# A change to a kernel

A Trainium2 kernel in raw Bass. Each change is traced through the code before it is run; then its result is given, and at the end why.

## The inputs

From the reference program:

~~~python
D_MODEL = 2048
BATCH = 1
SEQ = 256
DEPTH = 1
HEAD_DIM = 128
SB_HEADS = 6
SB_BLOCK = 128
DIL_GROUPS = ((128, 1), (512, 4), (2048, 16))
DIL_HEADS_PER_GROUP = 2
DIL_HEADS = DIL_HEADS_PER_GROUP * len(DIL_GROUPS)
GLA_HEADS = 4
GLA_DK = 128
GLA_DV = 256
GLA_GATE_RANK = 16
GLA_GATE_TAU = 16.0
GLA_CHUNK = 64
N_BRANCH = 3
D_FF = -(-8 * D_MODEL // (3 * 256)) * 256
N_MOD = 6
EPS = 1e-6
SB_W = SB_HEADS * HEAD_DIM
DIL_W = DIL_HEADS * HEAD_DIM
DIL_OUT_W = DIL_HEADS_PER_GROUP * HEAD_DIM
GLA_QK_W = GLA_HEADS * GLA_DK
GLA_V_W = GLA_HEADS * GLA_DV
IN_SPLITS = (SB_W, SB_W, SB_W, DIL_W, DIL_W, DIL_W, GLA_QK_W, GLA_QK_W, GLA_V_W, GLA_V_W, GLA_GATE_RANK, N_BRANCH * D_MODEL)
IN_WIDTH = sum(IN_SPLITS)
D_MIX = D_MODEL
ATT_HEADS = (D_MIX // 2) // HEAD_DIM
D_ATT = ATT_HEADS * HEAD_DIM
D_RNN = D_MIX - D_ATT
RNN_BLOCKS = 8
RNN_BLOCK = D_RNN // RNN_BLOCKS
CONV_WIDTH = 4
LRU_C = 8.0
Q_BLOCK = 128
COL_Q = 0
COL_K = COL_Q + D_ATT
COL_V = COL_K + D_ATT
def setup_inputs(seed=0):
    out = dict(first_inputs(seed))
    for name, value in second_inputs(seed + 1).items():
        if name != "x":
            out[name + "_2"] = value
    return out
def setup_inputs(seed=0):
    import zlib
    import numpy as np
    out = dict(_drawn_inputs(seed))
    spreads = {}
    factors = {'norm2_gain': 3.123,
     'sb_q_gain': 8.0,
     'sb_k_gain': 8.0,
     'dil_q_gain': 8.0,
     'dil_k_gain': 8.0,
     'b_gla_a': 8.0,
     'gla_out_gain': 8.0,
     'q_norm_2': 6.019,
     'k_norm_2': 8.0,
     'b_rec_gate_2': 8.0,
     'b_in_gate_2': 7.652,
     'ffn_norm_2': 3.129,
     'ple_norm_2': 8.0}
    for name, (base, spread) in spreads.items():
        noise = np.random.default_rng([zlib.crc32(name.encode()), seed]).standard_normal(out[name].shape)
        drawn = base * np.exp(spread * noise) if base else spread * noise
        out[name] = __import__('jax').numpy.asarray(drawn.astype(out[name].dtype))
    for name, factor in factors.items():
        out[name] = (out[name] * factor).astype(out[name].dtype)
    return out
~~~

## The kernel

This version passes the check below. Parts that the changes do not touch are left out, as marked.

~~~python
import concourse.bass as bass
from concourse import mybir
from contextlib import ExitStack
import numpy as np
F32 = mybir.dt.float32
F32R = mybir.dt.float32r
I32 = mybir.dt.int32
ACT = mybir.ActivationFunctionType
ALU = mybir.AluOpType
AX = mybir.AxisListType
P = 128
D = 2048
TB = 2
# ... lines 14 to 16 left out
DH = 128
QSCALE = DH ** -0.5
SB_HEADS, DIL_SLOTS, DIL_GROUPS, GLA_HEADS, FOX_HEADS = 6, 2, 3, 4, 8
DILATION = (1, 4, 16)
DV = 256
# ... lines 22 to 26 left out
HID = 256
# ... lines 28 to 37 left out
C_ID, C_U, C_STRICT, C_STRICTNEG, C_CAUSNEG, C_TRI, C_R, C_GMASK, C_DIL = 0, 128, 256, 384, 512, 640, 768, 1152, 1216
# ... lines 39 to 43 left out
C_ALL = C_MOE + M_ALL
# ... lines 45 to 84 left out
def program(nc, I, out):
    ctx = ExitStack()
    with ctx:
# ... lines 88 to 90 left out
        def S(name):
            if name not in sems:
                sems[name] = ctx.enter_context(nc.semaphore(name))
            return sems[name]
# ... lines 95 to 104 left out
        big = sb("big", [P, TB * PROJ1])
        def pair_tile(t):
            pair = raw[:, t % 8 - t % 2:t % 8 - t % 2 + 2].rearrange("p h a (b n) -> p h (a b) n", n=HID)
            return pair[:, :, 2 * (t % 2):2 * (t % 2) + 2].rearrange("p h k n -> p k h n")
        def over_heads(name, chunk, shape):
            return nc.alloc_sbuf_tensor_at(name, shape, F32, offset=bhi_at + 4 * chunk * TB * P)
# ... lines 111 to 113 left out
        ones = sb("ones", [P, 2 * P])
# ... lines 115 to 118 left out
        stat = sb("stat", [P, 64])
# ... lines 120 to 124 left out
        bank = [ctx.enter_context(nc.psum_tensor(f"bank{i}", [P, COLS], F32)) for i in range(8)]
        xf = xres[:].rearrange("p b n -> p (b n)")
        def region(base, off, n):
            return base[:, off:off + n]
# ... lines 129 to 140 left out
            def step(self, ins):
                ins.then_inc(self.sem, 1)
                self.n += 1
                self.eng.wait_ge(self.sem, self.n)
# ... lines 145 to 216 left out
        BR_TILES = (3, 1, 4)
# ... lines 218 to 229 left out
        GL_DECAY, GL_HEADS, GL_SCORES, GL_CHUNKS, GL_NORM, GL_OUT = 72, 80, 89, 97, 105, 110
# ... lines 231 to 255 left out
        RX, Q, K, V, RG = 3072, 0, 1024, 2048, 4096
# ... lines 257 to 267 left out
        def dil_step(u, i=0):
            return DIL_FIRST + 2 * (3 * u + i)
# ... lines 270 to 273 left out
        def _(sp):
# ... lines 275 to 288 left out
            sp.dma_start(ident[:], I["consts"][:, C_ID:C_ID + P]).then_inc(S("stored"), 16)
# ... lines 290 to 292 left out
            rows = [(0, 0, "b_ada", 96), (1, 0, "norm1_gain", 16), (1, 16, "norm2_gain", 16), (1, 32, "mix_norm_2", 16),
# ... lines 294 to 309 left out
            for part in range(1, ADA_PARTS):
                seen = 0
# ... lines 312 to 321 left out
            heads = [br_v[i][:, 2 * s:2 * s + 2, 0:COLS] for i in range(3) for s in range(BR_TILES[i])]
            for k, (is_product, j) in enumerate(FIRST_ORDER):
                load(t_branch + k, (gates + heads)[j] if is_product else ada_src(j, 7))
# ... lines 325 to 388 left out
        proj1 = big[:].rearrange("p (b n) -> p b n", b=TB)
# ... lines 390 to 400 left out
        w8, wlarge = (region(big, at, 16).rearrange("p (b n) -> p b n", b=TB) for at in (1792, 1808))
        wslot = region(big, 1824, 24).rearrange("p (j n) -> p j n", j=3)
        ghi, glo = over_big("ghi", 3072, [P, DC, 384]), over_big("glo", 9216, [P, DC, 384])
# ... lines 404 to 410 stand in the diff
        by_chunk = lambda v, n: v.rearrange("p (k n) -> p k n", n=n)
# ... lines 412 to 421 stand in the diff
                pool.dma_start(dst, src).then_inc(S(name), 16)
            fetch("x_landed", xres[:], I["x"].rearrange("(b p) n -> p b n", p=P))
            pool.wait_ge(S("norm_xn"), 2)
            fetch("x_landed", gain_ffn2[:].rearrange("p (g r) -> p g r", g=4), I["ffn_norm_2"].rearrange("(g p r) -> p g r", g=4, r=4))
            fetch("side1_landed", side1, w_in_v[:, :, A_COL:A_COL + 16])
            fetch("sbc_landed", region(xf, X_SBC, 3 * P), I["consts"][:, C_U:C_U + 3 * P])
            pool.wait_ge(S("sb_out"), SB_HEADS)
            for j in range(2):
# ... lines 430 to 438 stand in the diff
            fetch("side2_landed", side2, w_in2_v[:, :, PROJ2_QKV:PROJ2_QKV + F_COLS])
            fetch("side2_landed", forget_bias[:], I["b_forget_2"].rearrange("(a n) -> a n", a=1))
            fetch("foxc_landed", region(big, F_CAUS, 2 * P), I["consts"][:, C_CAUSNEG:C_CAUSNEG + 2 * P])
            pool.wait_ge(S("x_done"), 12)
            fetch("wrec_landed", r_w[0], I["w_rec_gate_2"].rearrange("k p n -> p k n"))
            fetch("wrec_landed", r_w[1], I["w_in_gate_2"].rearrange("k p n -> p k n"))
            pool.wait_ge(S("rnn_lo"), 2)
            pool.wait_ge(S("att_out"), DIL_SLOTS + FOX_HEADS)
            for g in range(4):
                for at, name in ((0, "w_router_group_2"), (4, "w_router_expert_2")):
                    n = 4 if at == 0 else N_EXPERTS
                    fetch("route_landed", route[:, 4 * g:4 * g + 4, at:at + n],
                          I[name].rearrange("(g p r) n -> p g r n", g=4, r=4)[:, g])
            fetch("table_landed", table, I["consts"][:, C_MOE:C_MOE + M_ALL])
            pool.wait_ge(moe_pe, PE_TOKENS + 1)
            pool.wait_ge(moe_dve, DVE_WSLOT)
            fetch("p_landed", p_rows, I["p_2"].rearrange("(b p) n -> p b n", p=P))
        vrows = region(big, 0, 3 * P)
        acc = region(big, 1024, 4 * COLS).rearrange("p (r n) -> p r n", r=2)
        acc1, acc0, acc2 = over_heads("acc1", 8, [P, 2 * COLS])[:], over_heads("acc0", 28, [P, 2 * COLS])[:], \
            region(xf, 256, 2 * COLS)
# ... lines 460 to 484 left out
        rows = gl_a16
        rstd, square_sums = rows[:, 0:2], rows[:, 16:24]
# ... lines 487 to 500 left out
        def chunk_cols(key, k):
            if "apart" in NORMS[key]:
                return slice(k // 4 * COLS + k % 4, (k // 4 + 1) * COLS, 4)
            return slice(k * P, (k + 1) * P)
# ... lines 505 to 508 left out
        def att_cols(kind, h):
            if kind == "sb":
                return proj1, h * DH, 768 + h * DH, 1536 + h * DH
            if kind == "dil":
                return proj1, 2304 + h * DH, 3072 + h * DH, 3840 + h * DH
# ... lines 514 to 519 left out
        ATT = {
            "dil": dict(units=DIL_SLOTS, per=DIL_GROUPS, head=lambda u, i: i * 2 + u, qkt=region(xf, X_QKT, 1024),
                        logit=region(xf, X_L2, 2304), pt=region(xf, X_PT, 768), dst=6),
# ... lines 523 to 529 left out
        qkt_sb = region(xf, X_QKT, 1024).rearrange("p (r i n) -> p r i n", r=2, i=2)
        l_sb = region(xf, X_L, 768).rearrange("p (r n) -> p r n", r=2)
        z_sb = region(xf, X_ZS, 768).rearrange("p (r n) -> p r n", r=2)
        u_tri, strict, strictneg = (region(xf, X_SBC + i * P, P) for i in range(3))
        negones = region(xf, X_SBC + 3 * P, P)
        negtri = region(xf, X_SBC + 4 * P, P)
        SQ1 = region(xf, 256, 3072).rearrange("p (r n) -> p r n", r=2)
        SQ2 = [proj2[:, b, RG:RG + 1024].rearrange("p (i n) -> p i n", i=2) for b in range(TB)]
        def qk_half(b, half):
            qk = proj2[:, b, 0:2048].rearrange("p (i n) -> p i n", i=2)
            return qk[:, :, half * COLS:(half + 1) * COLS]
        f_logit = stat[:, 48:64].rearrange("p (b n) -> p b n", b=TB)
        A0, A1 = proj1[:, 0, 0:4608], proj1[:, 1, 0:4608]
# ... lines 543 to 559 stand in the diff
        r_a = region(big, T2, 2048).rearrange("p (k n) -> p k n", k=RNN_CHUNKS)
        r_r, r_xc = (over_heads(name, at, [P, RNN_CHUNKS, TB * P]) for name, at in (("rnn_r", 0), ("rnn_xc", 8)))
        r_i, r_g = (over_heads(name, at, [P, RNN_CHUNKS, TB * P]) for name, at in (("rnn_i", 16), ("rnn_g", 24)))
        r_v = [by_chunk(proj2[:, b, RG:RG + 1024], TB * P) for b in range(TB)]
        r_m = [by_chunk(proj2[:, b, RX:RX + 1024], TB * P) for b in range(TB)]
        r_rg = r_m
        RNN_HALVES = (slice(0, 4), slice(4, 8))
# ... lines 567 to 576 left out
        def _(pe):
            mm = nc.tensor.matmul
            def products(t, r, parts, banks, first, last, slot=None, toks=(slice(0, P), slice(P, 2 * P))):
                pe.wait_ge(lo_ready, r * 8 + (t + 1))
                s = (t if slot is None else slot) % 4
                for c, (shi, slo, kc) in enumerate(parts):
                    for T, at in zip(toks, banks):
                        o = bank[at][:]
                        st, en = first and c == 0, last and c == len(parts) - 1
                        mm(o, shi[:, kc, T], whi[:, s, c], start=st, stop=False)
                        mm(o, shi[:, kc, T], wlo[:, s, c], start=False, stop=False)
                        ins = mm(o, slo[:, kc, T], whi[:, s, c], start=False, stop=en)
# ... lines 589 to 612 left out
            def gate_broadcast(key, quarters, diags):
                pe.wait_ge(S("gate_gd"), diags)
                for q in quarters:
                    if q >= 2:
                        pe.wait_ge(S("gate_bc"), 4 * (GATE_NO[key] - 1) + q - 1)
                    mm(bank[6 + q % 2][:], ones[:, 0:P], gate_dg[key][:, q * COLS:(q + 1) * COLS], start=True, stop=True)\
                        .then_inc(S("gate_gb"), 1)
            def normed(key, chunks=DC):
                pe.wait_ge(S("norm_lo"), 8 * NORMS[key]["no"] + chunks // 2)
            def side_products(n, no, chunks=range(DC)):
# ... lines 623 to 625 left out
                for k in chunks:
# ... lines 627 to 629 left out
                if DC - 1 in chunks:
                    ins.then_inc(S("side_mm"), 1)
            def side_flip(n, no, bias=None):
# ... lines 633 to 636 left out
                if bias is not None:
                    ins = mm(bank[7][:, TB * n:(TB + 1) * n], ones[0:1, 0:P], bias, start=True, stop=True)
# ... lines 639 to 666 left out
            for part in range(1, ADA_PARTS):
                seen = 0
                for i, is_product in enumerate(PART_ORDER):
                    if is_product:
                        pe.wait_ge(S("norm_lo"), 2 * part - 1 + seen % 2)
# ... lines 672 to 680 left out
            def sb_pe(p):
                for h in range(SB_HEADS):
# ... lines 683 to 685 left out
                    Z, C, O, sp_, W = bank[5], bank[6], bank[7], l_sb[:, h % 2], z_sb[:, h % 2]
# ... lines 687 to 709 left out
                    elif at == 7:
# ... lines 711 to 714 left out
                        mm(O[:, 0:P], proj1[:, 0, v:v + DH], W[:, 0:P], start=True, stop=True)
                        mm(O[:, P:256], proj1[:, 0, v:v + DH], W[:, P:256], start=True, stop=False)
                        mm(O[:, P:256], proj1[:, 1, v:v + DH], W[:, 256:384], start=False, stop=True)\
                            .then_inc(S("sb_o"), 1)
            def dil_pe(p):
                a = ATT["dil"]
                for n in range(DIL_SLOTS * DIL_GROUPS):
                    u, i = divmod(n, DIL_GROUPS)
                    at, past = p - dil_step(u, i), p - dil_step(u) - i
                    src, qcol, kcol, v = att_cols("dil", a["head"](u, i))
                    Z, T, O = bank[5], a["pt"][:, n % 2], bank[7]
# ... lines 726 to 743 left out
                    if past == 12:
# ... lines 745 to 748 left out
                        mm(O[:, 0:P], src[:, 0, v:v + DH], T[:, 0:P], start=(i == 0), stop=False, skip_group_check=True)
                        mm(O[:, P:256], src[:, 0, v:v + DH], T[:, P:256], start=False, stop=False, skip_group_check=True)
                        mm(O[:, P:256], src[:, 1, v:v + DH], T[:, 256:384], start=False, stop=(i == DIL_GROUPS - 1),
                           skip_group_check=True).then_inc(S("att_O"), 1)
                    if past == 11:
# ... lines 754 to 756 left out
                        L = a["logit"][:, u % 2, i]
# ... lines 758 to 760 left out
            def gla_pe(p):
                R = region(xf, G_R, 384)
                if p == GL_DECAY:
                    pe.wait_ge(S("glac_landed"), 48)
# ... lines 765 to 767 left out
                    ins.then_inc(S("gl_aT"), 1)
                for b in range(TB):
                    if p == GL_DECAY + 1 + 2 * b:
# ... lines 771 to 778 stand in the diff
                        mm(bank[5 + b][:], R[:, 256:384], gl_ls[:, b, :], start=True, stop=True).then_inc(S("gl_lc"), 1)
                for h in range(GLA_HEADS):
                    if p == GL_HEADS + 2 * h:
# ... lines 782 to 787 left out
                        for i, col in enumerate((4608 + h * P, 5120 + h * P)):
                            for b in range(TB):
                                nc.tensor.transpose(bank[4][:, i * 256 + b * P:i * 256 + (b + 1) * P],
                                                    proj1[:, b, col:col + P], ident[:])
                        for b in range(TB):
                            ins = mm(bank[7][:, b * 256:(b + 1) * 256], gl_ls[:, b, h * P:(h + 1) * P], R[:, 0:256],
                                     start=True, stop=True)
                        ins.then_inc(S("gl_cum"), 1)
# ... lines 796 to 831 stand in the diff
                        if k >= 3:
                            pe.wait_ge(S("gl_h"), k - 2)
                        for b in range(TB):
                            ins = nc.tensor.transpose(bank[4 + k % 3][:, b * P:(b + 1) * P], gl_og[:, b, k * P:(k + 1) * P],
# ... lines 836 to 838 left out
            for p in range(STEPS):
                if p < GATE_STEP:
                    q, k, tiles, base, n = p // 8, p % 8, 8, 0, n_proj1 + p // 8
                    shi, slo, pair = ahi, alo, 2 * (q % 2)
                else:
                    part, k, tiles = first_part(p)
                    n, pair = n_branch + part, 2 * (part % 2)
# ... lines 846 to 851 left out
                products(step_tile(p), 0, [(shi, slo, base + 2 * k), (shi, slo, base + 2 * k + 1)], (pair, pair + 1),
# ... lines 853 to 858 left out
                if p < GATE_STEP and p % 32 == 31:
# ... lines 860 to 862 left out
                    if p == 95:
                        pe.wait_ge(S("gl_qkm"), GLA_HEADS)
# ... lines 865 to 926 left out
            mm(bank[3][:, 0:TB * P], ones[:, 0:P], scale_dg, start=True, stop=True).then_inc(S("gate_gb"), 1)
# ... lines 928 to 964 left out
            def block2_tile(p):
                if p < OUT2_STEP:
                    q, s = p // 8, p % 8
                    n, shi, slo, first, last = n_proj2 + q, ahi, alo, s == 0, s == 7
                    pair = 2 * (q % 2)
                    if q == 0:
                        normed("n3", 2 * s + 2)
                else:
                    g, s = OUT2_ORDER[p - OUT2_STEP]
                    n, shi, slo, first, last, pair = n_out2 + g, bhi, blo, s == 0, s == 7, 2 * (g % 2)
# ... lines 975 to 981 left out
            def fox_pe(p):
# ... lines 983 to 989 left out
                if p == 35:
# ... lines 991 to 993 left out
                    C = bank[4][0:C_ROWS, 0:256]
# ... lines 995 to 997 left out
                for h in range(FOX_HEADS):
                    at, n = p - FOX_STEP[h], 6 + h
                    src, qcol, kcol, v = att_cols("fox", h)
                    Z, T, O, L = bank[5], a["pt"][:, h % 2], bank[7], a["logit"][:, h % 2, 0]
# ... lines 1002 to 1011 left out
                    elif at == 2:
                        pe.wait_ge(S("att_qkt"), 2 * (n + 1))
                        pe.wait_ge(S("fox_ck"), h + 1)
# ... lines 1015 to 1122 left out
            def moe_scatter(rnd, g):
# ... lines 1124 to 1127 left out
                for b in range(TB):
                    tok = token_of[:, rnd - 1, b * P:(b + 1) * P]
# ... lines 1130 to 1202 left out
        def _(act):
            A = nc.scalar.activation
            chain = Chain(act, "act_chain")
            def split_item(t, r, u, ru):
                act.wait_ge(landed[t % 8], r * 16 + 16 * (t // 8 + 1))
                act.wait_ge(tile_used, ru * 8 + (u + 1))
                A(whi[:, u % 4], raw[:, t % 8], ACT.Copy).then_inc(hi_ready, 1)
            def split_hi(t, r, up=False):
# ... lines 1211 to 1214 left out
                A(whi[:, t % 4], raw[:, t % 8], ACT.Copy).then_inc(hi_ready, 1)
            def split_moe(t, r):
# ... lines 1217 to 1219 left out
                A(whi[:, t % 4].rearrange("p k (h n) -> p k h n", h=2),
                  pair_tile(t), ACT.Copy).then_inc(hi_ready, 1)
            def gemm_split(t0):
                return lambda k, g, par: split_hi(t0 + k, g)
            def side_hi(src, n, name, count):
                act.wait_ge(S(name), count)
                A(side_parts(n)[0], src, ACT.Copy).then_inc(S("side_hi"), 1)
# ... lines 1227 to 1249 left out
            def late_root(key):
                act.wait_ge(S("norm_var"), NORMS[key]["stats"] + 1)
                A(rows[:, 4:6], rows[:, 2:4], ACT.Sqrt).then_inc(S("norm_std"), 1)
# ... lines 1253 to 1273 left out
            def gate_broadcast(key, quarters=range(4)):
                for q in quarters:
                    act.wait_ge(S("gate_gb"), 4 * (GATE_NO[key] - 1) + q + 1)
                    A(gate_bc[key][:, q * COLS:(q + 1) * COLS], bank[6 + q % 2][:], ACT.Copy).then_inc(S("gate_bc"), 1)
            def side_turn(no, n):
                act.wait_ge(S("side_mm"), no)
                A(side_t[no][0:n, :], bank[6][0:n, 0:256], ACT.Copy).then_inc(S("side_t"), 1)
# ... lines 1281 to 1284 left out
            A(rows[:, 8:9], ones[:, 0:1], ACT.Sqrt)
# ... lines 1286 to 1290 left out
            for k in range(DC):
                act.wait_ge(S("norm_T"), k + 1)
                A(xnt[:, k], bank[4 + k % 4][:, 0:256], ACT.Copy).then_inc(S("norm_h"), 1)
# ... lines 1294 to 1301 left out
            def proj_evac(proj, t0):
                def ev(g, par):
                    act.wait_ge(tile_used, g * 8 + (t0 - T_ADA + 8 + 4))
                    A(proj[:, 0, bass.ds(g * COLS, COLS)], bank[2 * par][:], ACT.Copy).then_inc(evac_act, 1)
                return ev
            def qk_norm_act(p, first, no, col):
                at = p - first
                if at in (0, 1):
                    last = group_of(col + 1535)
                    act.wait_ge(evac_dve if at else evac_act, last + 3)
                    A(SQ1[:, at], proj1[:, at, col:col + 1536], ACT.Square).then_inc(S("qk_sq"), 1)
# ... lines 1313 to 1315 left out
            def sb_act(p):
                for h in range(SB_HEADS):
                    at = p - sb_step(h)
                    Z, L, ZS = bank[5][:, 0:384], l_sb[:, h % 2], z_sb[:, h % 2]
                    if at == 2:
# ... lines 1321 to 1324 left out
                        A(ZS, Z, ACT.Copy).then_inc(S("sb_zs"), 1)
# ... lines 1326 to 1332 left out
                    elif at == 7:
                        act.wait_ge(S("sb_o"), h + 1)
                        A(bhi[:, h, :], bank[7][:, 0:256], ACT.Copy).then_inc(S("sb_ohi"), 1)
            def dil_act(p):
                a = ATT["dil"]
                for n in range(DIL_SLOTS * DIL_GROUPS):
                    u, i = divmod(n, DIL_GROUPS)
                    past = p - dil_step(u)
                    if past == 8 and i == 0:
                        act.wait_ge(S("att_max"), u + 1)
                        L = a["logit"][:, u % 2]
                        for qb, cols in ((0, slice(0, P)), (1, slice(P, 384))):
# ... lines 1345 to 1347 left out
                    elif past == 11 + i:
# ... lines 1349 to 1351 left out
                        A(a["pt"][:, n % 2], bank[6][:, 0:384], ACT.Copy).then_inc(S("att_pt"), 1)
                    if past == 14 and i == 0:
                        act.wait_ge(S("att_O"), DIL_GROUPS * (u + 1))
                        A(bhi[:, a["dst"] + u, :], bank[7][:, 0:256], ACT.Copy).then_inc(S("att_ohi"), 1)
# ... lines 1356 to 1362 stand in the diff
                        chain.step(A(gl_tmp[:, b], bank[5 + b][:], ACT.Abs))
                        chain.step(A(gl_tmp[:, b], gl_tmp[:, b], ACT.Exp, scale=-1.0))
                        A(gl_tmp[:, b], gl_tmp[:, b], ACT.Ln, bias=1.0).then_inc(S("gl_ln"), 1)
                    if p == GL_DECAY + 5 + 2 * b:
                        act.wait_ge(S("gl_lc"), b + 1)
                        A(gl_kd[:, b], bank[5 + b][:], ACT.Exp).then_inc(S("gl_elc"), 1)
                for h in range(GLA_HEADS):
                    if p == GL_HEADS + 2 * h:
# ... lines 1371 to 1373 left out
                        C = bank[7][:].rearrange("p (b e n) -> p b e n", b=TB, e=2)
                        E = gl_ex[:, h % 2].rearrange("p e (b n) -> p b e n", b=TB)
                        for e in range(2):
                            A(E[:, :, e], C[:, :, e], ACT.Exp)
# ... lines 1378 to 1393 stand in the diff
                    act.wait_ge(S("gl_var"), 1)
                    A(gl_ss, gl_ss, ACT.Sqrt).then_inc(S("gl_std"), 1)
                if GL_OUT <= p < GL_OUT + 4:
# ... lines 1397 to 1415 left out
            def step_work(p):
                if p < GATE_STEP and p % 8 == 7:
                    q = p // 8
                    act.wait_ge(tile_used, u_proj1 + p + 1 + 4)
                    A(proj1[:, 0, (LEAD + q) * COLS:(LEAD + q + 1) * COLS], bank[2 * (q % 2)][:], ACT.Copy)\
# ... lines 1421 to 1423 left out
                if p == 0:
                    act.wait_ge(S("side_mm"), 1)
                    A(side_t[1][0:16, :], bank[6][0:16, 0:256], ACT.Copy).then_inc(S("side_t"), 1)
                if p == 2:
                    act.wait_ge(S("side_done"), 1)
                    A(gl_a16[:], bank[7][:, 0:32], ACT.Copy)
# ... lines 1430 to 1436 left out
            def lead_evac(c):
                act.wait_ge(tile_used, 18 + 2 * c + 2 + 4)
                A(proj1[:, 0, c * COLS:(c + 1) * COLS], bank[2 * c][:], ACT.Copy).then_inc(evac_act, 1)
# ... lines 1440 to 1445 left out
            for part in range(1, ADA_PARTS):
                seen = 0
                for i, is_product in enumerate(PART_ORDER):
                    if is_product:
                        split_item(lead_tile(part, i), 0, 6 * (part - 1) + seen, 0)
                        seen += 1
# ... lines 1452 to 1524 left out
            def hidden_rounds(t0, n0, parts, rnd, prefix, q0, up0, follow, after=None):
# ... lines 1526 to 1538 left out
                def seen(g):
# ... lines 1540 to 1572 left out
            def fox_act(p):
                a = ATT["fox"]
                if p == 26:
                    act.wait_ge(S("side_mm"), 2)
                    A(side_t[2][0:8, :], bank[6][0:8, 0:256], ACT.Copy).then_inc(S("side_t"), 1)
# ... lines 1578 to 1583 left out
                if p == 35:
                    act.wait_ge(S("fox_c"), 1)
                    A(fox_cq[0:8], bank[4][0:8, 0:256], ACT.Copy).then_inc(S("fox_crow"), 1)
                    A(fox_cx[32:40], bank[4][32:40, 0:256], ACT.Copy).then_inc(S("fox_crow"), 1)
                for h in range(FOX_HEADS):
                    at, n, u = p - FOX_STEP[h], 6 + h, DIL_SLOTS + h
                    L = a["logit"][:, h % 2, 0]
                    if at == 0:
# ... lines 1592 to 1594 left out
                        A(fox_ck[:, h % 2], fox_cx, ACT.Identity, scale=fox_sel[:, h:h + 1]).then_inc(S("fox_ck"), 1)
# ... lines 1596 to 1601 left out
                    elif at == 5:
# ... lines 1603 to 1605 left out
                        A(a["pt"][:, h % 2], bank[6][:, 0:384], ACT.Copy).then_inc(S("att_pt"), 1)
                    elif at == 6:
                        act.wait_ge(S("att_O"), n + 1)
                        act.wait_ge(S("rnn_scan"), 2)
                        A(bhi[:, h, :], bank[7][:, 0:256], ACT.Copy).then_inc(S("att_ohi"), 1)
            def rnn_act(p):
                e1 = stat[:, 8:16]
                for k in range(RNN_CHUNKS):
                    if p == RX_STEP[k]:
                        act.wait_ge(S("rnn_T"), k + 1)
                        A(r_xp[:, k, 3:259], bank[4 + k % 2][:, 0:256], ACT.Copy).then_inc(S("rnn_copied"), 1)
# ... lines 1617 to 1623 left out
                for i in range(2):
# ... lines 1625 to 1645 left out
                    if p == RNN_GELU[i] + 3:
                        act.wait_ge(S("rnn_out"), i + 1)
                        A(bhi[:, 8 + 4 * i:12 + 4 * i, :], r_g[:, RNN_HALVES[i]], ACT.Copy).then_inc(S("rnn_hi"), 1)
                for j in range(4):
                    if p == RG_STEP[j]:
                        act.wait_ge(S("rnn_T"), RNN_CHUNKS + j + 1)
                        A(r_rg[j // 2][:, 2 * (j % 2):2 * (j % 2) + 2],
                          bank[4 + j % 2][:].rearrange("p (c n) -> p c n", c=2), ACT.Copy).then_inc(S("rnn_copied"), 1)
# ... lines 1654 to 1705 left out
            def moe_out_hi(rnd, g):
# ... lines 1707 to 1710 left out
                A(y_hi, bank[2 * (g % 2)][:], ACT.Copy).then_inc(evac_act, 1)
# ... lines 1712 to 1714 left out
            def moe_round(rnd, follow):
# ... lines 1716 to 1724 left out
                def hidden_hi(g, par):
                    act.wait_ge(S("hidT"), g + (FFN_PARTS + 8 * rnd + 1))
                    A(bhi[:, bass.ds(g * 2, 2), 0:nb * P],
                      bank[4][:].rearrange("p (c n) -> p c n", c=2)[:, :, 0:nb * P], ACT.Copy).then_inc(S("hhi"), 1)
# ... lines 1729 to 1731 left out
                for i in range(4, 36):
# ... lines 1733 to 1736 left out
                    if rnd == 0 and i == 6:
                        act.wait_ge(moe_pe, PE_TOKENS)
                        for j in range(2):
                            A(token_of[:, j], bank[6][:, j * 256:(j + 1) * 256], ACT.Copy).then_inc(moe_act, 1)
# ... lines 1741 to 1751 left out
            for i in range(4, 4 * 9 + 4):
# ... lines 1753 to 1757 left out
                if i == 7:
                    act.wait_ge(S("p_T"), 1)
                    A(bhi[:, 0:2, :], bank[6][:].rearrange("p (c n) -> p c n", c=2), ACT.Copy).then_inc(S("p_hi"), 1)
# ... lines 1761 to 1775 left out
        def _(dve):
# ... lines 1777 to 1805 left out
            def late_mean(key):
                dve.wait_ge(S("norm_ss"), NORMS[key]["ss"] + 8)
                step(V.reduce_sum(rstd, square_sums.rearrange("p (b g) -> p b g", b=TB), AX.X))
                V.tensor_scalar(rows[:, 2:4], rstd, 1.0 / D, EPS, ALU.mult, ALU.add).then_inc(S("norm_var"), 1)
            def late_scale(key):
                dve.wait_ge(S("norm_std"), NORMS[key]["stats"] + 1)
                V.reciprocal(rstd, rows[:, 4:6]).then_inc(S("x_scale"), 1)
# ... lines 1813 to 1837 left out
            V.memset(ones[:], 1.0).then_inc(S("ones_set"), 1)
# ... lines 1839 to 1896 left out
            def qk_norm_dve(p, first, no, col, gain):
# ... lines 1898 to 1910 left out
                if at in (4, 5):
                    b = at - 4
                    dve.wait_ge(evac_act if b == 0 else evac_dve, group_of(col + 1535) + 3)
                    v = proj1[:, b, col:col + 1536].rearrange("p (h n) -> p h n", n=DH)
                    step(V.tensor_tensor(v, v, stat[:, 16 + 12 * b:28 + 12 * b].rearrange("p (h a) -> p h a", a=1)
                                         .to_broadcast([P, 12, DH]), ALU.mult))
                if at == 5:
                    V.tensor_scalar(vec[:, gain:gain + 1], vec[:, gain:gain + 1], QSCALE, None, ALU.mult)\
# ... lines 1919 to 1927 left out
            def sb_dve(p):
                for h in range(SB_HEADS):
                    at = p - sb_step(h)
                    L, ZS = l_sb[:, h % 2], z_sb[:, h % 2]
# ... lines 1932 to 1948 left out
            def dil_dve(p):
                a = ATT["dil"]
                for n in range(DIL_SLOTS * DIL_GROUPS):
                    u, i = divmod(n, DIL_GROUPS)
                    at, past = p - dil_step(u, i), p - dil_step(u)
# ... lines 1954 to 1972 left out
                        step(V.tensor_scalar(L[:, :, 0:P], L[:, :, 0:P], stat[:, 12 + j:13 + j], None, ALU.mult))
                        V.tensor_scalar(L[:, :, P:384], L[:, :, P:384], stat[:, 13 + j:14 + j], None, ALU.mult)\
                            .then_inc(S("att_P"), 1)
# ... lines 1976 to 1981 stand in the diff
                        V.scalar_tensor_tensor(gl_ls[:, b], bank[5 + b][:], 0.0, gl_tmp[:, b], ALU.min, ALU.subtract)\
                            .then_inc(S("gl_ls"), 1)
# ... lines 1984 to 2015 stand in the diff
                        dve.wait_ge(S("gl_sq"), b + 1)
                        step(V.reduce_sum(gl_ss[:, 4 * b:4 * b + 4], gl_sq[:, b].rearrange("p (h n) -> p h n", n=DV), AX.X))
                    V.tensor_scalar(gl_ss, gl_ss, 1.0 / DV, EPS, ALU.mult, ALU.add).then_inc(S("gl_var"), 1)
                for b in range(TB):
                    if p == GL_NORM + 3 + b:
# ... lines 2021 to 2024 left out
                        for h in range(GLA_HEADS):
                            o = gl_og[:, b, h * DV:(h + 1) * DV]
                            col = 6656 + h * DV
                            ins = V.scalar_tensor_tensor(o, o, gl_ss[:, 4 * b + h:4 * b + h + 1],
                                                         proj1[:, b, col:col + DV], ALU.mult, ALU.mult)
# ... lines 2030 to 2049 left out
            def first_evac(p):
# ... lines 2051 to 2057 left out
                else:
                    dve.wait_ge(tile_used, u_proj1 + p + 1 + 4)
                    weighted(part - 3, 2 * (part % 2), slice(0, COLS), n)
            def step_work(p):
                if p < GATE_STEP and p % 8 == 7:
                    q = p // 8
                    dve.wait_ge(tile_used, u_proj1 + p + 1 + 4)
                    V.tensor_copy(proj1[:, 1, (LEAD + q) * COLS:(LEAD + q + 1) * COLS], bank[2 * (q % 2) + 1][:])\
# ... lines 2066 to 2083 left out
            def lead_evac(c):
                dve.wait_ge(tile_used, 18 + 2 * c + 2 + 4)
                V.tensor_copy(proj1[:, 1, c * COLS:(c + 1) * COLS], bank[2 * c + 1][:]).then_inc(evac_dve, 1)
# ... lines 2087 to 2093 left out
            for part in range(1, ADA_PARTS):
                seen = 0
                for i, is_product in enumerate(PART_ORDER):
                    t = lead_tile(part, i)
                    if is_product:
                        split_item(t, 0, 6 * (part - 1) + seen, 0)
# ... lines 2100 to 2616 left out
def kernel(**inputs):
# ... lines 2618 to 2621 left out
    for name in INPUTS:
# ... lines 2623 to 2625 left out
        aps[name] = nc.dram_tensor("in_" + name, a.shape, F32, kind="ExternalInput").ap()
    arrays["in_consts"] = shape_constants()
    aps["consts"] = nc.dram_tensor("in_consts", (P, C_ALL), F32, kind="ExternalInput").ap()
# ... lines 2629 to 2632 left out
~~~

## The check

Each version is built for the chip and then run in the instruction-level simulator with its race detector on. The run must end, and the outputs must be finite and agree with the reference within bounds. A version can fail by a data race, a semaphore race, a deadlock, NaN or inf, wrong values, a read of memory that it has not written, or a refusal by the build. The simulator fills memory that was never written with NaN and refuses most reads of bytes that still belong to an earlier tile.

## Change 1, to the kernel above

~~~diff
--- before.py
+++ after.py
@@ -404,7 +404,7 @@
         x_hi, x_lo = (t[:].rearrange("p (b k) a -> p b (k a)", b=TB) for t in (bhi, blo))
         y_hi, y_lo = (t[:, DC - 2:DC, :].rearrange("p k n -> p (k n)") for t in (ahi, alo))
         dil_mask = [proj1[:, j, 0:3 * 384].rearrange("p (h n) -> p h n", h=3) for j in range(2)]
-        G_R, G_MASK, G_W, G_B, G_AT, G_OG = 0, 384, 448, 960, 1472, 1728
+        G_R, G_W, G_AT, G_OG, G_BIAS_ROW = 0, 448, 1472, 1728, 32
         F_QKT, F_L, F_PT, F_CQ, F_CX, F_CK, F_FP, F_SEL, F_CAUS, F_U = (
             T2, T2 + 1024, T2 + 1792, T2 + 2560, T2 + 2816, T2 + 3072, T2 + 3584, T2 + 3664, T2 + 4736, T2 + 4864)
         side_t = {1: over_heads("side_t1", 24, [P, TB * P]), 2: region(big, T2 + 4064, 256), 3: region(big, 5376, 256)}
@@ -412,10 +412,10 @@
         r_w = [by_chunk(proj2[:, b, RG:RG + 1024], P) for b in range(TB)]
         C_ROWS, N2_SPLIT = 40, 8 * 2 + 8
         p_rows = region(big, 2560, 512).rearrange("p (b n) -> p b n", b=TB)
-        fox_cq, fox_cx = big[0:C_ROWS, F_CQ:F_CQ + 256], big[0:C_ROWS, F_CX:F_CX + 256]
-        fox_ck = big[0:C_ROWS, F_CK:F_CK + 512].rearrange("p (r n) -> p r n", r=2)
+        fox_cq, fox_cx = region(big, F_CQ, 256), region(big, F_CX, 256)
+        fox_ck = region(big, F_CK, 512).rearrange("p (r n) -> p r n", r=2)
         fox_f = region(big, F_FP, TB * C_ROWS).rearrange("p (b n) -> p b n", b=TB)
-        fox_sel = big[0:C_ROWS, F_SEL:F_SEL + 8]
+        fox_sel = region(big, F_SEL, 8)
         @block.gpsimd
         def _(pool):
             def fetch(name, dst, src):
@@ -430,9 +430,10 @@
                 at = C_DIL + j * 3 * 384
                 fetch("dmask_landed", proj1[:, j, 0:3 * 384], I["consts"][:, at:at + 3 * 384])
             pool.wait_ge(S("att_out"), DIL_SLOTS)
-            fetch("glac_landed", region(xf, G_R, 448), I["consts"][:, C_R:C_R + 448])
+            fetch("glac_landed", region(xf, G_R, 384), I["consts"][:, C_R:C_R + 384])
+            pool.wait_ge(S("gl_zero"), 1)
             fetch("glac_landed", xf[0:16, G_W:G_W + 512], I["w_gla_a"])
-            fetch("glac_landed", xf[0:1, G_B:G_B + 512], I["b_gla_a"].rearrange("(a n) -> a n", a=1))
+            fetch("glac_landed", xf[G_BIAS_ROW:G_BIAS_ROW + 1, G_W:G_W + 512], I["b_gla_a"].rearrange("(a n) -> a n", a=1))
             pool.wait_ge(S("mod_done"), 13)
             fetch("x_back", xres[:], I["x"].rearrange("(b p) n -> p b n", p=P))
             pool.wait_ge(S("norm_lo"), N2_SPLIT)
@@ -543,17 +544,19 @@
         gl_ls = A0[:, 0:1024].rearrange("p (b n) -> p b n", b=TB)
         gl_qm = A0[:, 1024:2048].rearrange("p (h n) -> p h n", h=4)
         gl_km = A0[:, 2048:3072].rearrange("p (h n) -> p h n", h=4)
-        gl_qc = A0[:, 3072:4096].rearrange("p (h n) -> p h n", h=4)
-        gl_sc = A0[:, 4096:4608].rearrange("p (s n) -> p s n", s=8)
+        gl_kdp = A0[:, 3072:4608].rearrange("p (c n) -> p c n", c=3)
+        gl_sc = A1[:, 0:1024].rearrange("p (b n) -> p b n", b=TB)
+        gl_qcp = A1[:, 1024:3072].rearrange("p (h c n) -> p h c n", h=4, c=4)
         gl_kd = over_heads("gl_kd", 12, [P, TB, 512])
-        gl_st = over_heads("gl_st", 24, [P, 4, DV])
+        gl_st = [over_heads("gl_st", 24, [P, 4, DV])[:], A0[:, 0:1024].rearrange("p (h n) -> p h n", h=4)]
+        gl_half = stat[:, 56:58]
         gl_ex = A1[:, 3072:4608].rearrange("p (r e n) -> p r e n", r=2, e=3)
         gl_og = region(xf, G_OG, 2048).rearrange("p (b n) -> p b n", b=TB)
         gl_tmp = region(xf, G_OG, 1024).rearrange("p (b n) -> p b n", b=TB)
         gl_a = gl_a16[:].rearrange("p (b n) -> p b n", b=TB)
         gl_sq = A0[:, 0:2048].rearrange("p (b n) -> p b n", b=TB)
         gl_htmp = A0[:, 2048:3072].rearrange("p (r n) -> p r n", r=4)
-        gl_at = xf[0:16, G_AT:G_AT + 256]
+        gl_at = region(xf, G_AT, 256)
         gl_el = stat[:, 32:48].rearrange("p (h c) -> p h c", h=4)
         gl_ss = stat[:, 48:56]
         r_xp = region(big, T2, 2080).rearrange("p (k n) -> p k n", k=RNN_CHUNKS)
@@ -771,8 +774,7 @@
                         pe.wait_ge(S("gl_at"), 1)
                         pe.wait_ge(S("att_log"), 6)
                         pe.wait_ge(S("att_pt"), 6)
-                        mm(bank[5 + b][:], gl_at[:, b * P:(b + 1) * P], xf[0:16, G_W:G_W + 512], start=True, stop=False)
-                        mm(bank[5 + b][:], ones[0:1, 0:P], xf[0:1, G_B:G_B + 512], start=False, stop=True)\
+                        mm(bank[5 + b][:], gl_at[:, b * P:(b + 1) * P], region(xf, G_W, 512), start=True, stop=True)\
                             .then_inc(S("gl_alin"), 1)
                     if p == GL_DECAY + 5 + 2 * b:
                         pe.wait_ge(S("gl_ls"), b + 1)
@@ -796,36 +798,37 @@
                 if p == GL_SCORES:
                     pe.wait_ge(S("gl_elc"), 2)
                     pe.wait_ge(S("gl_qkm"), GLA_HEADS)
-                    for h in range(GLA_HEADS):
-                        for c in range(4):
-                            b, rows = c // 2, slice(64 * (c % 2), 64 * (c % 2) + 64)
-                            tok = slice(c * 64, (c + 1) * 64)
-                            ins = mm(bank[5][rows, (h * 2 + b) * 64:(h * 2 + b + 1) * 64], gl_km[:, h, tok],
-                                     gl_qm[:, h, tok], start=True, stop=True)
-                    ins.then_inc(S("gl_sT"), 1)
+                    for b in range(TB):
+                        tok = slice(b * P, (b + 1) * P)
+                        for h in range(GLA_HEADS):
+                            ins = mm(bank[5 + b][:, h * P:(h + 1) * P], gl_km[:, h, tok], gl_qm[:, h, tok],
+                                     start=True, stop=True)
+                        ins.then_inc(S("gl_sT"), 1)
                 if GL_CHUNKS <= p < GL_CHUNKS + 8:
                     c, pair = divmod(p - GL_CHUNKS, 2)
-                    b, rows = c // 2, slice(64 * (c % 2), 64 * (c % 2) + 64)
-                    tok = slice(c * 64, (c + 1) * 64)
+                    b, heads = c // 2, (2 * pair, 2 * pair + 1)
+                    value = lambda h: proj1[:, b, 5632 + h * DV:5632 + (h + 1) * DV]
                     if p == GL_CHUNKS:
-                        pe.wait_ge(S("gl_sc"), 1)
-                        pe.wait_ge(S("gl_kd"), 2)
+                        pe.wait_ge(S("gl_sc"), 2)
+                        pe.wait_ge(S("gl_kd"), 3)
                         pe.wait_ge(S("gl_ex"), 8)
                         pe.wait_ge(S("mod_done"), 9)
                         evacuated(12)
                     else:
-                        pe.wait_ge(S("gl_og"), 4 * c + 2 * pair)
                         pe.wait_ge(S("gl_state"), min(12, 4 * c + 2 * pair))
-                    for h in (2 * pair, 2 * pair + 1):
-                        v = 5632 + h * DV
-                        O = bank[4 + h % 2][rows, 0:DV]
-                        ins = mm(O, gl_sc[rows, h * 2 + b, :], proj1[rows, b, v:v + DV], start=True, stop=(c == 0))
-                        if c > 0:
-                            ins = mm(O, gl_qc[:, h, tok], gl_st[:, h], start=False, stop=True)
-                        if c < 3:
-                            ins = mm(bank[6 + h % 2][:, 0:DV], gl_kd[rows, b, h * P:(h + 1) * P], proj1[rows, b, v:v + DV],
-                                     start=True, stop=True)
-                        ins.then_inc(S("gl_o"), 1)
+                    if c < 3:
+                        for h in heads:
+                            mm(bank[6 + h % 2][:, 0:DV], gl_kdp[:, c, h * P:(h + 1) * P], value(h), start=True, stop=True)\
+                                .then_inc(S("gl_u"), 1)
+                    if c % 2 == 1:
+                        if 4 * b + 2 * pair > 0:
+                            pe.wait_ge(S("gl_og"), 4 * b + 2 * pair)
+                        for h in heads:
+                            O = bank[4 + h % 2][:, 0:DV]
+                            if b == 1:
+                                mm(O, gl_qcp[:, h, 2], gl_st[1][:, h], start=True, stop=False)
+                            mm(O, gl_qcp[:, h, c], gl_st[0][:, h], start=(b == 0), stop=False)
+                            mm(O, gl_sc[:, b, h * P:(h + 1) * P], value(h), start=False, stop=True).then_inc(S("gl_o"), 1)
                 if GL_OUT <= p < GL_OUT + 4:
                     for k in (2 * (p - GL_OUT), 2 * (p - GL_OUT) + 1):
                         pe.wait_ge(S("gl_fin"), 1)
@@ -1356,7 +1359,8 @@
             def gla_act(p):
                 if p == GL_DECAY:
                     act.wait_ge(S("gl_aT"), 1)
-                    A(gl_at, bank[4][0:16, 0:256], ACT.Copy).then_inc(S("gl_at"), 1)
+                    act.wait_ge(S("gl_zero"), 1)
+                    A(gl_at[0:16], bank[4][0:16, 0:256], ACT.Copy).then_inc(S("gl_at"), 1)
                 for b in range(TB):
                     if p == GL_DECAY + 1 + 2 * b:
                         act.wait_ge(S("gl_alin"), b + 1)
@@ -1378,16 +1382,16 @@
                         A(E[:, :, 2], C[:, :, 1], ACT.Exp, scale=-1.0).then_inc(S("gl_ex"), 2)
                 if GL_CHUNKS <= p < GL_CHUNKS + 8:
                     c, pair = divmod(p - GL_CHUNKS, 2)
-                    b, rows = c // 2, slice(64 * (c % 2), 64 * (c % 2) + 64)
-                    for h in (2 * pair, 2 * pair + 1):
-                        act.wait_ge(S("gl_o"), 4 * c + h + 1)
-                        A(gl_og[rows, b, h * DV:(h + 1) * DV], bank[4 + h % 2][rows, 0:DV], ACT.Copy).then_inc(S("gl_og"), 1)
+                    b = c // 2
+                    for h in (2 * pair, 2 * pair + 1) if c % 2 == 1 else ():
+                        act.wait_ge(S("gl_o"), 4 * b + h + 1)
+                        A(gl_og[:, b, h * DV:(h + 1) * DV], bank[4 + h % 2][:, 0:DV], ACT.Copy).then_inc(S("gl_og"), 1)
                 for b in range(TB):
                     if p == GL_CHUNKS + 1 + b:
                         act.wait_ge(evac_act if b == 0 else evac_dve, 17)
                         A(proj1[:, b, 6656:7680], proj1[:, b, 6656:7680], ACT.Silu).then_inc(S("gl_silu"), 1)
                 if p == GL_NORM:
-                    act.wait_ge(S("gl_og"), 16)
+                    act.wait_ge(S("gl_og"), 8)
                     for b in range(TB):
                         A(gl_sq[:, b], gl_og[:, b], ACT.Square).then_inc(S("gl_sq"), 1)
                 if p == GL_NORM + 2:
@@ -1976,6 +1980,15 @@
                     elif past == 14:
                         out_lo("dil", u, a["dst"] + u, bank[7][:, 0:256])
             def gla_dve(p):
+                if p == dil_step(1) + 14:
+                    step(V.memset(region(xf, G_W, 512), 0.0))
+                    step(V.memset(gl_at, 0.0))
+                    V.memset(gl_at[G_BIAS_ROW:G_BIAS_ROW + 1], 1.0).then_inc(S("gl_zero"), 1)
+                if p == dil_step(1) + 16:
+                    step(V.memset(A1[:, 1024:3072], 0.0))
+                if p == GL_DECAY + 1:
+                    dve.wait_ge(S("glac_landed"), 48)
+                    step(V.tensor_scalar(gl_half, xf[:, G_R + 63:G_R + P:64], 16.0, None, ALU.mult))
                 for b in range(TB):
                     if p == GL_DECAY + 2 + 2 * b:
                         dve.wait_ge(S("gl_ln"), b + 1)
@@ -1984,32 +1997,38 @@
                     if p == GL_DECAY + 6 + 2 * b:
                         dve.wait_ge(S("gl_elc"), b + 1)
                         dve.wait_ge(evac_act if b == 0 else evac_dve, 13)
-                        V.tensor_tensor(gl_kd[:, b], gl_kd[:, b], proj1[:, b, 5120:5632], ALU.mult).then_inc(S("gl_kd"), 1)
+                        for c in ((0, 1), (2,))[b]:
+                            V.scalar_tensor_tensor(gl_kdp[:, c], gl_kd[:, b], gl_half[:, c % 2:c % 2 + 1],
+                                                   proj1[:, b, 5120:5632], ALU.mult, ALU.mult).then_inc(S("gl_kd"), 1)
                 for h in range(GLA_HEADS):
                     if p == GL_HEADS + 1 + 2 * h:
                         dve.wait_ge(S("gl_ex"), 2 * (h + 1))
                         T, E = bank[4], gl_ex[:, h % 2]
-                        V.scalar_tensor_tensor(gl_qc[:, h], T[:, 0:256], QSCALE, E[:, 0], ALU.mult, ALU.mult)
+                        by_half = lambda v: v.rearrange("p (b c n) -> p b c n", b=TB, c=2)
+                        spread = gl_qcp[:, h].rearrange("p (b c) (x n) -> p b (c x) n", b=TB, x=2)[:, :, 0:4:3]
+                        V.scalar_tensor_tensor(spread, by_half(T[:, 0:256]), QSCALE, by_half(E[:, 0]), ALU.mult, ALU.mult)
                         V.scalar_tensor_tensor(gl_qm[:, h], T[:, 0:256], QSCALE, E[:, 1], ALU.mult, ALU.mult)
                         V.tensor_copy(gl_el[:, h], E[:, 0, 63:256:64])
                         V.tensor_tensor(gl_km[:, h], T[:, 256:512], E[:, 2], ALU.mult).then_inc(S("gl_qkm"), 1)
                 if p == GL_SCORES + 1:
-                    dve.wait_ge(S("gl_sT"), 1)
-                    mask = region(xf, G_MASK, 64)
-                    V.tensor_tensor(gl_sc, bank[5][:].rearrange("p (s n) -> p s n", s=8),
-                                    mask.rearrange("p (a n) -> p a n", a=1).to_broadcast([P, 8, 64]), ALU.mult)\
-                        .then_inc(S("gl_sc"), 1)
+                    by_head = lambda v: v.rearrange("p (h n) -> p h n", h=GLA_HEADS)
+                    seen = region(xf, G_R, P).rearrange("p (a n) -> p a n", a=1).to_broadcast([P, GLA_HEADS, P])
+                    for b in range(TB):
+                        dve.wait_ge(S("gl_sT"), b + 1)
+                        V.scalar_tensor_tensor(by_head(gl_sc[:, b]), by_head(bank[5 + b][:]), 16.0, seen, ALU.mult, ALU.mult)\
+                            .then_inc(S("gl_sc"), 1)
                 if GL_CHUNKS <= p < GL_CHUNKS + 6:
                     c, pair = divmod(p - GL_CHUNKS, 2)
                     for h in (2 * pair, 2 * pair + 1):
-                        dve.wait_ge(S("gl_o"), 4 * c + h + 1)
-                        U = bank[6 + h % 2][:, 0:DV]
+                        dve.wait_ge(S("gl_u"), 4 * c + h + 1)
+                        U, old, new = bank[6 + h % 2][:, 0:DV], gl_st[(c + 1) % 2][:, h], gl_st[c % 2][:, h]
                         if c == 0:
-                            ins = V.tensor_copy(gl_st[:, h], U)
+                            ins = V.tensor_copy(new, U)
                         else:
                             dve.wait_ge(S("gl_state"), 4 * (c - 1) + h + 1)
-                            ins = V.scalar_tensor_tensor(gl_st[:, h], gl_st[:, h], gl_el[:, h, c:c + 1], U,
-                                                         ALU.mult, ALU.add)
+                            if c == 2:
+                                dve.wait_ge(S("gl_o"), h + 1)
+                            ins = V.scalar_tensor_tensor(new, old, gl_el[:, h, c:c + 1], U, ALU.mult, ALU.add)
                         ins.then_inc(S("gl_state"), 1)
                 if p == GL_NORM + 1:
                     for b in range(TB):
~~~

### Trace

1. Inventory, in diff order.
 - Offsets: `G_MASK` and `G_B` go, `G_BIAS_ROW = 32` arrives; W stays at xf 448:960, AT at 1472:1728.
 - `fox_cq`, `fox_cx`, `fox_ck`, `fox_sel` widen from 40 to 128 partitions.
 - Pool: R fetch shrinks to 384 columns; W and bias fetches wait `gl_zero`; bias lands in row 32 of W.
 - Views: `gl_kdp` A0 3072:4608, `gl_sc` A1 0:1024, `gl_qcp` A1 1024:3072, second state A0 0:1024, `gl_half` stat 56:58.
 - PE: one K=128 decay product; scores in banks 5 and 6; chunks use new `gl_u`, with `gl_o` and `gl_og` now 8 in total.
 - ACT: `gl_at[0:16]` after `gl_zero`; full-row `gl_og` copies on odd c.
 - DVE: three memsets, a memset of `gl_qcp`, `gl_half`, three `gl_kdp` products, spread q, masks, alternating state.

2. Decay product. Does any of the 128 rows hold unwritten bytes? DVE runs `step(V.memset(region(xf, G_W, 512), 0.0))`, `step(V.memset(gl_at, 0.0))`, then row 32 of `gl_at` to 1.0 with `gl_zero`. Each `step` waits for completion, so `gl_zero`=1 covers all three. Pool writes W rows 0:16 and bias row 32 after it; ACT writes `gl_at[0:16]` after it. PE waits `glac_landed` 48 (three DMAs, 16 each, the full sum) and `gl_at` 1. Row 32 contributes 1.0 times bias, the remaining rows zero. Partition starts are 0 and 32. Values match the old two products.

3. Do these memsets overwrite dilated-attention data in xf? They run at `dil_step(1) + 14`. The last PV product is past 12 for i=2, which is that same PE step, and it increments `att_O` to 6. DVE's `elif past == 14: out_lo(...)` reads bank 7 there, so it must follow `att_O`. The body of `out_lo` and the order of `dil_dve` and `gla_dve` are left out; with the definition order, PE's reads of `pt` are finished before the memset. The logit and transpose reads precede on PE and ACT.

4. Can `gl_zero` deadlock? PE already waits `glac_landed` 48 at p=72, which needs `att_out` 2, which comes from the step `dil_step(1)+14` work. So that step lies no later than 72, and `gl_zero` comes from it. The `gl_qcp` memset two steps later is at most 74, ahead of the first spread write at 81. No cycle.

5. `gl_qcp` memset over A1 1024:3072 touches the second mask's tail (1024:1152), stick-breaking columns and dilated q (2304:3072). The mask is read by DVE, and PE's reads finished before `att_O` 6. Block-1 `gl_sc` is written at 90 over columns 0:1024, later still. A0 3072:4608 (`gl_kdp`, p=78) held dilated k and v, also finished.

6. `gl_half`: `G_R + 63:G_R + P:64` gives columns 63 and 127, two elements. R's first block feeds the in-chunk cumulative sum; with GLA_GATE_TAU 16 its entries are 1/16 for j<=i inside a 64-token chunk. Times 16, column 63 is 1 on rows 0:64 and column 127 is 1 on rows 64:128. The read follows `glac_landed` 48, and the write is stepped before p=78. The constants function is left out, but the diff's scale and the decay agree.

7. `gl_kdp`: b=0 writes c=0,1 with halves 0,1; b=1 writes c=2 with half 0. Three increments meet `gl_kd` 3. U for c=1 therefore sums only rows 64:128 of block 0, and c=2 only rows 0:64 of block 1. Right.

8. Spread q: `gl_qcp[:, h]` is [P,4,128]; the (c x) axis has stride 64 and `0:4:3` picks 0 and 3. Chunk 0 lands in half 0 of slot 0, chunk 1 in half 1 of slot 1, likewise 2 and 3. Shapes are [P,2,2,64] on all sides: three free dimensions, one PSUM input. The Trainium skill describes three 3-D patterns for this layout class. The other halves keep the memset zero.

9. Scores. Bank 5 was protected by `gl_elc` 2, as was bank 6. DVE waits `gl_sT` 1 then 2; the chunks wait `gl_sc` 2. Could the mod work at p=95 reuse bank 6 early? Its lines are left out; products at 95 need DVE-made low parts under the visible four-tile look-ahead, which places DVE's step 90 before them. Could a cross-chunk score overflow and become NaN against a zero mask? The exponents are centred per chunk, so a cross pair is of the same size as an in-chunk pair with j>i, which the old code also computed and masked.

10. Chunk sync. c=0: pair 0 increments `gl_u` 1,2; pair 1 waits `gl_state` 2, freeing banks 6 and 7. c=1, pair 0: `gl_state` 4, U to 5,6, then O in banks 4,5 from st[0]. Bank 4's reader of the transposed q and k closed with `gl_qkm`, bank 5's with `gl_sc`. Pair 1 waits `gl_og` 2. DVE c=1 writes st[1] from st[0], so PE's read of st[0] is undisturbed. DVE c=2 rewrites st[0] only after `gl_o` h+1, issued by that head's c=1 product. PE c=3 waits `gl_state` 12 and `gl_og` 4, then 6. Old state after chunk 1 is st[1], after chunk 2 st[0]: slots 2 and 3 use exactly those. Each wait has an earlier producer.

11. st[1] covers `gl_ls`; its cumulative products finished before `gl_ex` 8. `gl_sq` later overwrites st[1], after `gl_og` 8, which follows `gl_o` 8. Each O group has a single start and stop; the b=1 group has three products.

12. Fox views. ACT now reads `fox_cx` and `fox_sel` on 128 rows, while the visible copies fill only `fox_cq[0:8]` and `fox_cx[32:40]`. Rows 8:32 already had to be filled by left-out lines before the change, through these same names; a whole-view fill now widens with the view. Nothing printed shows rows 40 up unwritten, and nothing printed shows them filled. This remains the main uncertainty.

13. Weighing. The riskiest new access is DVE's c=2 rewrite of st[0], closed by `dve.wait_ge(S("gl_o"), h + 1)`. The fox widening rests on unseen lines. No printed line yields a fault, so a pass is the forecast.

Verdict before the run: it passes the check (chance of passing: 77 in 100).

### Result

The version was refused by the build.

~~~text
AssertionError: scalar_tensor_tensor: out lowers to [[15360, 128], [256, 2], [192, 2], [1, 64]], which has 3 free dimensions of more than one element; the compiler back end takes at most two besides the partition dimension (contiguous dimensions merge: slice or rearrange the operand so that they do, or issue one scalar_tensor_tensor per outer index) (the compiler back end: "ScalarTensorTensor instruction requires 2D or 3D inputs")
  line 1779, in program: @block.vector
  line 2135, in _: step_work(p - 4)
  line 2100, in step_work: gla_dve(p)
  line 2009, in gla_dve: V.scalar_tensor_tensor(spread, by_half(T[:, 0:256]), QSCALE, by_half(E[:, 0]), ALU.mult, ALU.mult)
~~~

## Trying a fix

The message refuses the output of the spread product, added by change 1. Its first pair, [15360, 128], is the partition dimension. Of the rest, [256, 2] is the block, [192, 2] comes from `0:4:3` over pieces of 64 elements (3 * 64), and [1, 64] is the run. Since 192 is not 64, and 256 is not 2 * 192, nothing merges: three free dimensions, where two are allowed. The two `by_half` inputs are contiguous and merge. A repair can keep the two landing places per block but give each instruction one block, leaving [192, 2] and [1, 64]. Issuing it per b does that, without moving the layout that PE reads. The other printed scalar_tensor_tensor calls are within two: contiguous `by_head` views merge, and `seen` has a broadcast and a run.

~~~diff
--- before.py
+++ after.py
@@ -2007,5 +2007,7 @@
                         by_half = lambda v: v.rearrange("p (b c n) -> p b c n", b=TB, c=2)
                         spread = gl_qcp[:, h].rearrange("p (b c) (x n) -> p b (c x) n", b=TB, x=2)[:, :, 0:4:3]
-                        V.scalar_tensor_tensor(spread, by_half(T[:, 0:256]), QSCALE, by_half(E[:, 0]), ALU.mult, ALU.mult)
+                        for b in range(TB):
+                            V.scalar_tensor_tensor(spread[:, b], by_half(T[:, 0:256])[:, b], QSCALE, by_half(E[:, 0])[:, b],
+                                                   ALU.mult, ALU.mult)
                         V.scalar_tensor_tensor(gl_qm[:, h], T[:, 0:256], QSCALE, E[:, 1], ALU.mult, ALU.mult)
                         V.tensor_copy(gl_el[:, h], E[:, 0, 63:256:64])
~~~

Each call now writes [192, 2] and [1, 64] from inputs of the same shape, so the refusal goes. The same 256 values land in the same places, and `gl_qkm` still rises at the later `gl_km` product on the same engine, so no count changes. What remains is what the build never reached: the fox views widened to 128 rows, whose filling rests on left-out lines, and the reuse of bank 6 for scores. A pass is likely. Chance of passing: 79 in 100.

The patched version failed with a data race.

~~~text
RaceCondition: Single-core race (core 0)
WRITE(big) without proper synchronization with prior op READ(big) which is PE instruction #1889, but this WRITE is only synchronized with PE instructions through #1886.
Prior Instruction I-4860 :  PE Matmult out=[dt.float32@bank4_set:[[512, 128], [1, 256]]] in=[dt.float32@big_set+13312:[[15360, 128], [1, 256]], dt.float32@big_set+8192:[[15360, 128], [1, 128]]] start_tensor_calc=False stop_tensor_calc=True tile_size=(128, 128) tile_position=(0, 0)  update:S[gl_o]++1
Current Instruction I-15428 : ACT Activation out=[dt.float32@big_set+8192:[[15360, 128], [1, 512]]] in=[dt.float32@bank1_set:[[512, 128], [1, 512]], 0, 1, 0] func=ActivationFunctionType.Sigmoid  update:S[evac_act]++1
~~~

### A second try, on top of the first

The first fault is gone; a race that it hid now shows. The reader, #1889, takes values at big+13312 (7680 + 5632, head 0) and `gl_sc` at big+8192, which is A1 512, block 1. It is the third product of c=3, pair 0, at p=103; #1886 is likely the last product that ACT waits for in that step. ACT's Sigmoid, in a left-out line, writes 512 columns from bank 1 there, likely a gate. Change 1 set this off by putting `gl_sc` in A1 0:1024. Waiting there for `gl_o` 8 would likely deadlock, since pair 1 needs `gl_og` 6 from ACT. So block 1 moves to A0 1024:1536, the first two heads of `gl_qm`: `gl_sT` 2 ends the score reads, and `gl_sq` comes after `gl_og` 8.

~~~diff
--- before.py
+++ after.py
@@ -546,5 +546,5 @@
         gl_km = A0[:, 2048:3072].rearrange("p (h n) -> p h n", h=4)
         gl_kdp = A0[:, 3072:4608].rearrange("p (c n) -> p c n", c=3)
-        gl_sc = A1[:, 0:1024].rearrange("p (b n) -> p b n", b=TB)
+        gl_sc = [A1[:, 0:512], A0[:, 1024:1536]]
         gl_qcp = A1[:, 1024:3072].rearrange("p (h c n) -> p h c n", h=4, c=4)
         gl_kd = over_heads("gl_kd", 12, [P, TB, 512])
@@ -829,5 +829,5 @@
                                 mm(O, gl_qcp[:, h, 2], gl_st[1][:, h], start=True, stop=False)
                             mm(O, gl_qcp[:, h, c], gl_st[0][:, h], start=(b == 0), stop=False)
-                            mm(O, gl_sc[:, b, h * P:(h + 1) * P], value(h), start=False, stop=True).then_inc(S("gl_o"), 1)
+                            mm(O, gl_sc[b][:, h * P:(h + 1) * P], value(h), start=False, stop=True).then_inc(S("gl_o"), 1)
                 if GL_OUT <= p < GL_OUT + 4:
                     for k in (2 * (p - GL_OUT), 2 * (p - GL_OUT) + 1):
@@ -2018,5 +2018,5 @@
                     for b in range(TB):
                         dve.wait_ge(S("gl_sT"), b + 1)
-                        V.scalar_tensor_tensor(by_head(gl_sc[:, b]), by_head(bank[5 + b][:]), 16.0, seen, ALU.mult, ALU.mult)\
+                        V.scalar_tensor_tensor(by_head(gl_sc[b]), by_head(bank[5 + b][:]), 16.0, seen, ALU.mult, ALU.mult)\
                             .then_inc(S("gl_sc"), 1)
                 if GL_CHUNKS <= p < GL_CHUNKS + 6:
~~~

The Sigmoid no longer meets block 1, and block 0 is read for the last time at p=100, before p=103's products. The new place is written after `gl_sT` 2 and reused by `gl_sq` only after `gl_o` 8, so no wait or count changes. The risk is left-out writers: further gates over `gl_qcp` in A1 1024:3072, which likely end after p=104, and the fox rows. A pass is the likelier outcome. Chance of passing: 77 in 100.

The patched version passed the check.

The passing run confirms the per-block calls and the new place of `gl_sc` block 1; the patched version was not run on a chip. Both faults are cured, with no wait added and nothing of the change given up. The Sigmoid's role as a gate and ACT's last awaited product are inferred, since their lines are left out. The pass shows no other clash on this check, but not which left-out code fills the fox rows.

## Why change 1 failed

By the build's message, a `scalar_tensor_tensor` operand may keep at most two free dimensions of more than one element once contiguous ones merge. Before the change the q product went to `gl_qc[:, h]`, one contiguous run, so the limit was never near.

The race has its own rule: a buffer must be free from its first write until its last read is ordered before the next writer, whichever engine that is. Before the change `gl_sc` stood in A0 4096:4608, and the printed linear-attention views left A1 0:3072 unused. The change took columns there that ACT also writes, and no wait orders that write after chunk 3's read. At its new place the next printed writer, `gl_sq`, is ordered by `gl_o` and `gl_og`.

On a chip. The build refuses this version, so no program exists and nothing reaches a chip.

The trace in hindsight. Step 8 went wrong. It reached the illegal shape itself, "Shapes are [P,2,2,64] on all sides: three free dimensions", and then closed it with "The Trainium skill describes three 3-D patterns for this layout class". The page on DVE scalar operands says that `s3s3d3_tt` has three 3-D patterns and no immediate; this call carries the immediate `QSCALE`, so that layout is not its own. The steps were never formed, so "on all sides" also hid that the inputs merge while the output cannot.

Step 5 missed the race. It asked only who had used the columns before, and wrote "Block-1 `gl_sc` is written at 90 over columns 0:1024, later still". Block 1 takes 512:1024, and its reads at p=103 and 104 were never set against a later writer. That writer is left out, so the columns were an open question, and step 12 named the fox rows as "the main uncertainty" instead. Step 13's "No printed line yields a fault" falls with step 8.

Step 9 was not refuted, but its claim that cross-chunk exponents are "of the same size" rests on the constants that build R, which are left out. The patched version computes and masks the same scores and passed, so no NaN arose from them on the check's inputs.

To carry over. When a change rearranges or slices an operand of a `scalar_tensor_tensor`, write its [step, count] list, merge what is contiguous, and count the free dimensions left: the build here allows two. Do this for each operand separately, because equal logical shapes can lower differently. When a change moves a buffer, look for the next writer of its new place as well as the last reader, and treat left-out lines as possible writers.
